# A change to a kernel

A Trainium2 kernel in Tile for eight cores. Each change is traced through the code before it is run; then its result is given, and at the end why.

## The reference

~~~python
import jax, jax.numpy as jnp
from jax import lax
import numpy as np
D_MODEL = 1024
BATCH = 1
SEQ = 512
DEPTH = 1
HEAD_DIM = 64
N_HEADS_SB = 8
N_HEADS_FOX = 8
D_SB = N_HEADS_SB * HEAD_DIM
D_FOX = N_HEADS_FOX * HEAD_DIM
D_MIX = D_SB + D_FOX
D_IN = 3 * D_SB + 3 * D_FOX + N_HEADS_FOX
D_FF = 2816
D_PLE = 256
BLOCK_Q = 128
EPS = 1e-6
FFN_RES_WEIGHT = 0.5
FORGET_BIAS_INIT = 3.0
kernel_name = "hybrid_stickbreak_fox_macaron_block"
def rms_norm(x, g):
    xf = x.astype(jnp.float32)
    y = xf * lax.rsqrt(jnp.mean(xf * xf, axis=-1, keepdims=True) + EPS)
    return (y * g.astype(jnp.float32)).astype(x.dtype)
def swiglu(h, w_gate, w_up, w_down):
    return (jax.nn.silu(h @ w_gate) * (h @ w_up)) @ w_down
def split_heads(t, n_heads):
    b, s, _ = t.shape
    return t.reshape(b, s, n_heads, HEAD_DIM).transpose(0, 2, 1, 3)
def merge_heads(t):
    b, h, s, d = t.shape
    return t.transpose(0, 2, 1, 3).reshape(b, s, h * d)
def stick_breaking_block(q_blk, k_pre, v_pre, q_start):
    n_q = q_blk.shape[2]
    n_k = k_pre.shape[2]
    z = jnp.einsum('bhqd,bhkd->bhqk', q_blk.astype(jnp.float32), k_pre.astype(jnp.float32)) * (HEAD_DIM ** -0.5)
    t_idx = q_start + jnp.arange(n_q)[:, None]
    s_idx = jnp.arange(n_k)[None, :]
    causal = s_idx < t_idx
    log_1m_beta = jnp.where(causal, jax.nn.log_sigmoid(-z), 0.0)
    tail = lax.cumsum(log_1m_beta, axis=3, reverse=True) - log_1m_beta
    a = jnp.where(causal, jnp.exp(jax.nn.log_sigmoid(z) + tail), 0.0)
    return jnp.einsum('bhqk,bhkd->bhqd', a, v_pre.astype(jnp.float32))
def forgetting_block(q_blk, k_pre, v_pre, fcum_q, fcum_k, q_start):
    n_q = q_blk.shape[2]
    n_k = k_pre.shape[2]
    logits = jnp.einsum('bhqd,bhkd->bhqk', q_blk.astype(jnp.float32), k_pre.astype(jnp.float32)) * (HEAD_DIM ** -0.5)
    logits = logits + fcum_q[..., :, None] - fcum_k[..., None, :]
    t_idx = q_start + jnp.arange(n_q)[:, None]
    s_idx = jnp.arange(n_k)[None, :]
    logits = jnp.where(s_idx <= t_idx, logits, -jnp.inf)
    w = jax.nn.softmax(logits, axis=-1)
    return jnp.einsum('bhqk,bhkd->bhqd', w, v_pre.astype(jnp.float32))
def token_mixer(h, w_in, b_forget, sb_group_g, fox_group_g, w_out):
    b, s, _ = h.shape
    proj = h @ w_in
    o = np.cumsum([0, D_SB, D_SB, D_SB, D_FOX, D_FOX, D_FOX, N_HEADS_FOX])
    q_sb = split_heads(proj[..., o[0]:o[1]], N_HEADS_SB)
    k_sb = split_heads(proj[..., o[1]:o[2]], N_HEADS_SB)
    v_sb = split_heads(proj[..., o[2]:o[3]], N_HEADS_SB)
    q_fx = split_heads(proj[..., o[3]:o[4]], N_HEADS_FOX)
    k_fx = split_heads(proj[..., o[4]:o[5]], N_HEADS_FOX)
    v_fx = split_heads(proj[..., o[5]:o[6]], N_HEADS_FOX)
    f_logit = proj[..., o[6]:o[7]].astype(jnp.float32) + b_forget.astype(jnp.float32)
    fcum = lax.cumsum(jax.nn.log_sigmoid(f_logit), axis=1).transpose(0, 2, 1)
    outs_sb, outs_fx = [], []
    for i in range(s // BLOCK_Q):
        s0 = i * BLOCK_Q
        s1 = s0 + BLOCK_Q
        outs_sb.append(stick_breaking_block(q_sb[:, :, s0:s1], k_sb[:, :, :s1], v_sb[:, :, :s1], s0))
        outs_fx.append(forgetting_block(q_fx[:, :, s0:s1], k_fx[:, :, :s1], v_fx[:, :, :s1],
                                        fcum[:, :, s0:s1], fcum[:, :, :s1], s0))
    o_sb = merge_heads(jnp.concatenate(outs_sb, axis=2))
    o_fx = merge_heads(jnp.concatenate(outs_fx, axis=2))
    merged = jnp.concatenate([rms_norm(o_sb, sb_group_g), rms_norm(o_fx, fox_group_g)], axis=-1)
    return merged.astype(h.dtype) @ w_out
def setup_float32(seed: int = 0) -> dict:
    key = jax.random.key(0)
    ks = iter(jax.random.split(key, 32))
    def dense(shape, fan_in):
        return jax.random.normal(next(ks), (DEPTH,) + shape, jnp.float32) * (fan_in ** -0.5)
    def gain(dim):
        return 1.0 + 0.02 * jax.random.normal(next(ks), (DEPTH, dim), jnp.float32)
    inp = {}
    inp["x"] = jax.random.normal(next(ks), (BATCH, SEQ, D_MODEL), jnp.float32)
    inp["p"] = jax.random.normal(next(ks), (DEPTH, BATCH, SEQ, D_PLE), jnp.float32)
    inp["ffn1_pre_g"] = gain(D_MODEL)
    inp["ffn1_w_gate"] = dense((D_MODEL, D_FF), D_MODEL)
    inp["ffn1_w_up"] = dense((D_MODEL, D_FF), D_MODEL)
    inp["ffn1_w_down"] = dense((D_FF, D_MODEL), D_FF)
    inp["ffn1_post_g"] = gain(D_MODEL)
    inp["mix_pre_g"] = gain(D_MODEL)
    inp["w_in"] = dense((D_MODEL, D_IN), D_MODEL)
    inp["b_forget"] = FORGET_BIAS_INIT + 0.5 * jax.random.normal(next(ks), (DEPTH, N_HEADS_FOX), jnp.float32)
    inp["sb_group_g"] = gain(D_SB)
    inp["fox_group_g"] = gain(D_FOX)
    inp["w_out"] = dense((D_MIX, D_MODEL), D_MIX)
    inp["mix_post_g"] = gain(D_MODEL)
    inp["ffn2_pre_g"] = gain(D_MODEL)
    inp["ffn2_w_gate"] = dense((D_MODEL, D_FF), D_MODEL)
    inp["ffn2_w_up"] = dense((D_MODEL, D_FF), D_MODEL)
    inp["ffn2_w_down"] = dense((D_FF, D_MODEL), D_FF)
    inp["ffn2_post_g"] = gain(D_MODEL)
    inp["ple_pre_g"] = gain(D_MODEL)
    inp["w_ple_gate"] = dense((D_MODEL, D_MODEL), D_MODEL)
    inp["w_ple_proj"] = dense((D_PLE, D_MODEL), D_PLE)
    inp["ple_post_g"] = gain(D_MODEL)
    return inp
def reference_float32(x, p, ffn1_pre_g, ffn1_w_gate, ffn1_w_up, ffn1_w_down, ffn1_post_g,
              mix_pre_g, w_in, b_forget, sb_group_g, fox_group_g, w_out, mix_post_g,
              ffn2_pre_g, ffn2_w_gate, ffn2_w_up, ffn2_w_down, ffn2_post_g,
              ple_pre_g, w_ple_gate, w_ple_proj, ple_post_g):
    for i in range(DEPTH):
        f1 = swiglu(rms_norm(x, ffn1_pre_g[i]), ffn1_w_gate[i], ffn1_w_up[i], ffn1_w_down[i])
        x = x + FFN_RES_WEIGHT * rms_norm(f1, ffn1_post_g[i])
        m = token_mixer(rms_norm(x, mix_pre_g[i]), w_in[i], b_forget[i],
                        sb_group_g[i], fox_group_g[i], w_out[i])
        x = x + rms_norm(m, mix_post_g[i])
        f2 = swiglu(rms_norm(x, ffn2_pre_g[i]), ffn2_w_gate[i], ffn2_w_up[i], ffn2_w_down[i])
        x = x + FFN_RES_WEIGHT * rms_norm(f2, ffn2_post_g[i])
        gate = jax.nn.sigmoid(rms_norm(x, ple_pre_g[i]) @ w_ple_gate[i])
        e = gate * (p[i] @ w_ple_proj[i])
        x = x + rms_norm(e, ple_post_g[i])
    return x
_drawn_inputs = setup_float32
def setup_float32(seed=0):
    import zlib
    import numpy as np
    out = dict(_drawn_inputs(seed))
    spreads = {}
    factors = {'ffn1_pre_g': 3.938,
     'ffn1_post_g': 5.565,
     'mix_pre_g': 3.333,
     'sb_group_g': 23.919,
     'fox_group_g': 24.442,
     'mix_post_g': 12.32,
     'ffn2_pre_g': 24.019,
     'ffn2_post_g': 37.685,
     'ple_pre_g': 33.9,
     'ple_post_g': 24.111}
    for name, (base, spread) in spreads.items():
        noise = np.random.default_rng([zlib.crc32(name.encode()), seed]).standard_normal(out[name].shape)
        drawn = base * np.exp(spread * noise) if base else spread * noise
        out[name] = __import__('jax').numpy.asarray(drawn.astype(out[name].dtype))
    for name, factor in factors.items():
        out[name] = (out[name] * factor).astype(out[name].dtype)
    return out
def setup_inputs():
    return {k: jnp.asarray(v).astype(jnp.bfloat16) for k, v in setup_float32(0).items()}
def reference(**inputs):
    out = reference_float32(**{k: v.astype(jnp.float32) for k, v in inputs.items()})
    return jax.tree.map(lambda v: v.astype(jnp.bfloat16), out)
~~~

## The kernel

This version passes the check below. Parts that the changes do not touch are left out, as marked.

~~~python
import concourse.bass as bass
from concourse import mybir
AF = mybir.ActivationFunctionType
ALU = mybir.AluOpType
BF = mybir.dt.bfloat16
F16 = mybir.dt.float16
F32 = mybir.dt.float32
# ... lines 8 to 13 stand in the diff
    spec = {
        "p": (None, None, a, None),
        "b_forget": (None, a),
    }
    for n in ("ffn1", "ffn2"):
        spec[n + "_w_gate"] = (None, None, a)
# ... lines 20 to 22 left out
class Kernel:
    def __init__(self, tc, ins, outs, pool, pp):
        self.tc, self.nc, self.ins, self.out = tc, tc.nc, ins, outs[0]
        self.pool, self.pp = pool, pp
        self.n = 0
    def sb(self, shape, dt, name, tag=None):
        return self.pool.tile(shape, dt, name=name, tag=tag or name)
# ... lines 30 to 36 left out
    def mm(self, out, lhsT, rhs, start, stop, share=False):
        return self.nc.tensor.matmul(out, lhsT, rhs, start=start, stop=stop, skip_group_check=share)
    def buffers(self):
        sb = self.sb
        self.B = [self.pp.tile([128, 512], F32, name=f"bank{i}") for i in range(8)]
        self.rs = {}
# ... lines 43 to 49 stand in the diff
        t = self.rs[1] + self.ag[1] + [self.oin] + self.ag[2] + self.rs[2] + [self.fin]
        return [x[:] for x in t]
    def consts(self):
        nc, sb = self.nc, self.sb
# ... lines 54 to 60 stand in the diff
        self.epss = sb([128, 1], F32, "epss")
        self.un = sb([128, 128], F16, "un")
        self.negones = sb([128, 128], F16, "negones")
        self.masksb = sb([128, 128], BF, "masksb")
# ... lines 65 to 75 stand in the diff
        v.tensor_copy(self.identb[:], self.ident[:])
    def consts_late(self):
        nc = self.nc
# ... lines 79 to 86 stand in the diff
        g.memset(self.masksb[:], 0.0)
        sel(self.masksb[:], 0, -1, 1, ALU.is_gt, NEG)
        g.memset(self.maskfx[:], 0.0)
        sel(self.maskfx[:], 0, 1, -1, ALU.is_ge, NEG)
        g.memset(self.tri[:], 1.0)
        sel(self.tri[:], 0, -1, 1, ALU.is_ge, 0.0, 512)
        g.memset(self.blkb[:], 0.0)
        g.memset(self.blkb[0:64, 0:64], 1.0)
        g.memset(self.blkb[64:128, 64:128], 1.0)
        g.memset(self.pair[:], 0.0)
        for b in (-64, 0, 64):
            sel(self.pair[:], b, 1, -1, ALU.not_equal, 1.0)
    def load_first(self):
        nc, sb, ins = self.nc, self.sb, self.ins
# ... lines 101 to 118 stand in the diff
        self.wd[n] = self.sb([128, 3, 1024], BF, f"wd{n}", "wd")
    def load_gu(self, n, j):
        nc = self.nc
        r = slice(j * 256, (j + 1) * 256)
        a = nc.sync.dma_start(out=self.wg[n][j][:], in_=self.ins[f"ffn{n}_w_gate"][0, r, :].rearrange("(k p) f -> p k f", p=128))
        nc.sync.dma_start(out=self.wu[n][j][:], in_=self.ins[f"ffn{n}_w_up"][0, r, :].rearrange("(k p) f -> p k f", p=128))
        return a
    def load_down(self, n):
        nc = self.nc
        w = self.ins[f"ffn{n}_w_down"]
        a = nc.sync.dma_start(out=self.wd[n][:, 0:2, :], in_=w[0, 0:256, :].rearrange("(k p) f -> p k f", p=128))
        nc.sync.dma_start(out=self.wd[n][0:96, 2, :], in_=w[0, 256:352, :])
        return a
    def load_small(self):
        nc, sb, ins = self.nc, self.sb, self.ins
        names = ["ffn1_post_g", "mix_pre_g", "mix_post_g", "ffn2_pre_g", "ffn2_post_g", "ple_pre_g"]
        self.gv = sb([56, 128], BF, "gv")
        for i, n in enumerate(names):
# ... lines 137 to 139 left out
        self.bfg = sb([128, 1], BF, "bfg")
        nc.sync.dma_start(out=self.bfg[:], in_=ins["b_forget"][0:1, 0:1].to_broadcast([128, 1]))
        self.xo = sb([64, 1024], BF, "xo")
        self.pid = nc.sync.partition_id()
        nc.sync.dma_start(out=self.xo[:], in_=ins["x"][0, bass.ds(self.pid * 64, 64), :])
    def load_win(self):
        nc, sb, ins = self.nc, self.sb, self.ins
# ... lines 147 to 155 left out
    def load_wout(self, gate):
        nc = self.nc
        self.wo = self.sb([128, 8, 1024], BF, "wo")
        w = self.ins["w_out"]
        for h in range(2):
            for s in range(0, 8, 4):
                r = slice(h * 512 + s * 64, h * 512 + (s + 4) * 64)
                d = nc.sync.dma_start(
                    out=self.wo[h * 64:(h + 1) * 64, s:s + 4, :], in_=w[0, r, :].rearrange("(s p) n -> p s n", p=64)
                )
                if h == 0 and s == 0:
                    self.after(d, gate)
    def load_ple(self, gate):
        nc, sb, ins = self.nc, self.sb, self.ins
        self.prow = sb([64, 256], BF, "prow")
        d = nc.sync.dma_start(out=self.prow[:], in_=ins["p"][0, 0, :, :])
        self.after(d, gate)
        self.wpp = sb([128, 2, 1024], BF, "wpp")
        nc.sync.dma_start(out=self.wpp[:], in_=ins["w_ple_proj"][0].rearrange("(k p) f -> p k f", p=128))
        self.gpo = sb([128, 512], BF, "gpo")
        for h in range(2):
            nc.sync.dma_start(
                out=self.gpo[h * 64:(h + 1) * 64, :],
                in_=ins["ple_post_g"][0:1, h * 512:(h + 1) * 512].to_broadcast([64, 512]),
            )
    def load_pleg(self, gate):
        nc, sb, ins = self.nc, self.sb, self.ins
        self.wpg = [sb([128, 1024], BF, f"wpg{k}", f"early{k}") for k in range(8)]
        for k in range(8):
            d = nc.sync.dma_start(out=self.wpg[k][:], in_=ins["w_ple_gate"][0, k * 128:(k + 1) * 128, :])
            if k == 0:
                self.after(d, gate)
    def rstd(self, out, ss, scale, eps):
        nc = self.nc
        self.n += 1
# ... lines 191 to 312 stand in the diff
            h = self.hk(1, k)
            self.mm(B[0][:], self.wq[:, k, 0:128], h, k == 0, k == 7)
            self.mm(B[1][:], self.wq[:, k, 128:256], h, k == 0, k == 7)
            for i in range(4):
                bank, o = B[2 + i // 2], (i % 2) * 129
                first = k == 0 and i % 2 == 0
                self.mm(bank[:, o:o + 128], h[:, i * 128:(i + 1) * 128], self.wq[:, k, 256:384], first, k == 7, share=True)
                self.mm(bank[:, o + 128:o + 129], h[:, i * 128:(i + 1) * 128], self.wf[:, k, :], False, k == 7, share=True)
        self.q = sb([128, 512], F16, "q")
        self.k = sb([128, 512], F16, "k")
        self.v = sb([128, 4, 128], F16, "v")
# ... lines 324 to 326 left out
        for i in range(2):
            fv = B[2 + i][:, 0:258].rearrange("p (i c) -> p i c", i=2)
            nc.scalar.activation(spf[:, 2 * i:2 * i + 2], fv[:, :, 128], AF.Softplus, bias=self.negb[:], scale=-1.0)
        fhi = sb([128, 4], BF, "fhi")
        flo = sb([128, 4], BF, "flo")
# ... lines 332 to 337 left out
    def attention(self):
        nc, B, sb = self.nc, self.B, self.sb
# ... lines 340 to 368 left out
        for i in (3, 2, 1, 0):
            w = (i + 1) * 128
            P[i] = sb([128, w], F16, f"P{i}")
            ssum[i] = sb([128, 1], F32, f"ssum{i}")
            nc.scalar.activation(P[i][:], nl[i][:], AF.Exp, bias=nm[i][:], scale=-1.0, accum_out=ssum[i][:])
        a = [sb([128, 512 - j * 128], F16, f"a{j}") for j in range(4)]
        for j in range(4):
            nc.scalar.activation(a[j][:], z[j], AF.Exp)
        osb, ofx = B[3][0:64, :], B[7][64:128, :]
        so = sb([128, 8, 64], F16, "so")
        PT = sb([128, 4, 512], F16, "PT")
        first = True
        dg = {}
        for i in (3, 2, 1, 0):
            rc = sb([128, 1], F32, f"rc{i}")
            dg[i] = sb([128, 128], F16, f"dg{i}")
            nc.vector.reciprocal(rc[:], ssum[i][:])
            nc.vector.tensor_scalar_mul(dg[i][:], self.ident[:], rc[:])
            for j in range(i + 1):
                self.mm(L[i][:, j * 128:(j + 1) * 128], P[i][:, j * 128:(j + 1) * 128], dg[i][:], True, True)
            nc.vector.tensor_copy(PT[:, 0:i + 1, i * 128:(i + 1) * 128], L[i].rearrange("p (j c) -> p j c", c=128))
        for j in range(4):
            self.mm(osb[:, j * 128:512], v[:, j, 0:64], a[j][:], j == 0, j == 3)
        for i in (3, 2, 1, 0):
            for j in range(i + 1):
                self.mm(ofx[:, i * 128:(i + 1) * 128], v[:, j, 64:128], PT[:, j, i * 128:(i + 1) * 128], j == 0, j == i)
# ... lines 395 to 475 stand in the diff
        self.load_ple(gate)
        for j in range(4):
# ... lines 478 to 539 stand in the diff
            )
def kernel(tc, ins, outs):
    with tc.sbuf_pool(name="sb", bufs=1) as pool, tc.psum_pool(name="ps", bufs=1) as pp:
# ... lines 543 to 547 stand in the diff
~~~

## The check

Each version is built for the chip and then run in the instruction-level simulator with its race detector on. The run must end, and the outputs must be finite and agree with the reference within bounds. A version can fail by a data race, a semaphore race, a deadlock, NaN or inf, wrong values, a read of memory that it has not written, or a refusal by the build. The simulator fills memory that was never written with NaN and refuses most reads of bytes that still belong to an earlier tile. Tile gives a tile its slot at its first write; tiles of one tag take their slots in the order in which the code first writes them, while other ready work may be reordered; a deadlock over slots is found when the kernel is built.

## Change 1, to the kernel above

~~~diff
--- before.py
+++ after.py
@@ -8,6 +8,7 @@
 EPS = 1e-6
 ACT_SCALE = 2.0 ** -6
 NEG = -1.0e30
+AGC = ((0, 1), (1, 4), (4, 8))
 LN_SET = "natural_log_exp_and_others"
 def input_shard_spec():
     a = ("core_a", "core_b", "hbm")
@@ -43,7 +44,7 @@
         self.ag = {}
         for n in (1, 2):
             self.rs[n] = [sb([128, 8, 2, 64], F16, f"rsin{n}_{c}") for c in range(4)]
-            self.ag[n] = [sb([128, 4, 8, 64], F16, f"agin{n}_{c}") for c in range(2)]
+            self.ag[n] = [sb([128, b - a, 8, 64], F16, f"agin{n}_{a}") for a, b in AGC]
         self.oin = sb([128, 8, 64], F16, "oin")
         self.fin = sb([128, 8, 512], BF, "fin")
     def shared(self):
@@ -54,7 +55,6 @@
         g = nc.gpsimd
         self.identb = sb([128, 128], BF, "identb")
         self.ident = sb([128, 128], F16, "ident")
-        self.ident32 = sb([128, 128], F32, "ident32")
         self.onesb = sb([128, 128], BF, "onesb")
         self.blkb = sb([128, 128], BF, "blkb")
         self.eps = sb([128, 1], F32, "eps")
@@ -65,11 +65,17 @@
         self.maskfx = sb([128, 128], BF, "maskfx")
         self.tri = sb([128, 512], BF, "tri")
         self.pair = sb([128, 128], F32, "pair")
+        self.one32 = sb([1, 1], F32, "one32")
+        nc.vector.memset(self.one32[:], 1.0)
         v = nc.vector
         v.memset(self.eps[:], EPS)
         v.memset(self.epss[:], EPS * ACT_SCALE * ACT_SCALE)
+        self.wrm = sb([128, 512], BF, "wrm")
+        self.twosb = sb([128, 128], BF, "twosb")
+        v.memset(self.onesb[:], 1.0)
+        v.memset(self.wrm[:], 0.0)
         v.memset(self.ident[:], 1.0)
-        v.memset(self.onesb[:], 1.0)
+        v.memset(self.twosb[:], 2.0)
         def sel(t, base, mult, step, op, fill, n=128):
             g.affine_select(out=t, in_=t, pattern=[[step, n]], compare_op=op, fill=fill, base=base, channel_multiplier=mult)
         sel(self.ident[:], 0, 1, -1, ALU.is_equal, 0.0)
@@ -79,8 +85,6 @@
         g, v = nc.gpsimd, nc.vector
         def sel(t, base, mult, step, op, fill, n=128):
             g.affine_select(out=t, in_=t, pattern=[[step, n]], compare_op=op, fill=fill, base=base, channel_multiplier=mult)
-        g.memset(self.ident32[:], 1.0)
-        sel(self.ident32[:], 0, 1, -1, ALU.is_equal, 0.0)
         g.memset(self.un[:], -1.0)
         sel(self.un[:], 0, 1, -1, ALU.is_ge, 0.0)
         g.memset(self.negones[:], -1.0)
@@ -101,18 +105,20 @@
         x = ins["x"]
         self.x = [sb([128, 1024], BF, f"x{i}", f"early{i}") for i in range(4)]
         self.gpre = sb([8, 128], BF, "gpre")
+        self.wg, self.wu, self.wd = {}, {}, {}
+        def ldx(i, h=None, eng=None):
+            c = slice(0, 1024) if h is None else slice(h * 512, h * 512 + 512)
+            (eng or nc.sync).dma_start(out=self.x[i][:, c], in_=x[0, i * 128:(i + 1) * 128, c])
+        ldx(0, 0)
+        ldx(0, 1, nc.scalar)
+        ldx(1)
         nc.scalar.dma_start(out=self.gpre[:], in_=ins["ffn1_pre_g"][0, :].rearrange("(k p) -> k p", p=128))
-        self.wg, self.wu, self.wd = {}, {}, {}
-        def ldx(i):
-            nc.sync.dma_start(out=self.x[i][:], in_=x[0, i * 128:(i + 1) * 128, :])
-        ldx(0)
-        ldx(1)
         self.alloc_ffn(1)
-        for j in range(4):
-            self.load_gu(1, j)
+        self.load_gu(1, 0)
         ldx(2)
         ldx(3)
-        self.load_down(1)
+        for j in range(1, 4):
+            self.load_gu(1, j)
     def alloc_ffn(self, n):
         self.wg[n] = [self.sb([128, 2, 352], BF, f"wg{n}_{j}", f"wg{j}") for j in range(4)]
         self.wu[n] = [self.sb([128, 2, 352], BF, f"wu{n}_{j}", f"wu{j}") for j in range(4)]
@@ -191,122 +197,170 @@
         t = self.sb([128, ss.shape[1]], F32, f"ln{self.n}")
         nc.scalar.activation(t[:], ss, AF.Ln, bias=eps[:, 0:1], scale=scale)
         return nc.scalar.activation(out, t[:], AF.Exp, scale=-0.5)
+    def warm(self, n, bank, cols=512):
+        for _ in range(n):
+            self.mm(self.B[bank][:, 0:cols], self.onesb[:], self.wrm[:, 0:cols], True, True)
     def prenorm_x(self):
         nc, B = self.nc, self.B
         self.hT = [self.sb([128, 8, 256], F16, f"hT{h}") for h in range(2)]
         self.gp = self.sb([128, 8], F32, "gp")
-        self.mm(B[7][:, 0:8], self.gpre[:], self.identb[0:8, 0:8], True, True)
-        nc.vector.tensor_copy(self.gp[:], B[7][:, 0:8])
-        self.xs = []
-        for i in range(4):
-            self.xs.append(self.sb([128, 1024], F16, f"xs{i}", f"early{i + 4}"))
-    def scale_x(self, i):
+        self.dg = [self.sb([128, 128], F16, f"dgx{i}") for i in range(4)]
+    def stat_x(self, i):
         nc = self.nc
-        ss = self.sb([128, 1], F32, f"ss{i}")
+        a = self.sb([128, 1], F32, f"ssa{i}")
+        b = self.sb([128, 1], F32, f"ssb{i}")
         r = self.sb([128, 1], F32, f"r{i}")
-        if i % 2 == 0:
-            j = self.sb([128, 1024], BF, f"junk{i}", f"junk{i % 2}")
-            nc.scalar.activation(j[:], self.x[i][:], AF.Square, accum_out=ss[:])
+        j = self.sb([128, 1024], BF, f"junk{i}", f"junk{i % 2}")
+        nc.scalar.activation(j[:, 0:512], self.x[i][:, 0:512], AF.Square, accum_out=a[:])
+        nc.vector.tensor_tensor_reduce(
+            out=j[:, 512:1024], in0=self.x[i][:, 512:1024], in1=self.x[i][:, 512:1024], scale=1.0 / 1024, scalar=EPS,
+            op0=ALU.mult, op1=ALU.add, accum_out=b[:],
+        )
+        self.rstd(r[:], a[:], 1.0 / 1024, b)
+        nc.vector.tensor_scalar_mul(self.dg[i][:], self.ident[:], r[:])
+    def trans_x(self, half, kp, bank):
+        st = self.B[bank]
+        for i in range(2):
+            for kk in range(2):
+                k, c = kp * 2 + kk, kk * 256 + i * 128
+                t = half * 2 + i
+                self.mm(st[:, c:c + 128], self.x[t][:, k * 128:(k + 1) * 128], self.dg[t][:], True, True)
+    def evac_x(self, half, kp, bank, eng):
+        nc, st = self.nc, self.B[bank]
+        k = kp * 2
+        if eng is nc.scalar:
+            for kk in range(2):
+                nc.scalar.activation(
+                    self.hT[half][:, k + kk, :], st[:, kk * 256:kk * 256 + 256], AF.Copy, scale=self.gp[:, k + kk:k + kk + 1]
+                )
         else:
-            j = self.sb([128, 1024], BF, f"junk{i}", f"junk{i % 2}")
-            nc.vector.tensor_tensor_reduce(
-                out=j[:], in0=self.x[i][:], in1=self.x[i][:], scale=1.0, scalar=0.0, op0=ALU.mult, op1=ALU.add, accum_out=ss[:]
-            )
-        self.rstd(r[:], ss[:], 1.0 / 1024, self.eps)
-        nc.vector.tensor_scalar_mul(self.xs[i][:], self.x[i][:], r[:])
-    def trans_x(self, half, kp):
-        nc = self.nc
-        st = self.B[6 + kp % 2]
-        for kk in range(2):
-            k = kp * 2 + kk
-            for i in range(2):
-                c = kk * 256 + i * 128
-                self.mm(st[:, c:c + 128], self.xs[half * 2 + i][:, k * 128:(k + 1) * 128], self.ident[:], True, True)
-        k = kp * 2
-        nc.scalar.activation(self.hT[half][:, k, :], st[:, 0:256], AF.Copy, scale=self.gp[:, k:k + 1])
-        nc.vector.tensor_scalar_mul(self.hT[half][:, k + 1, :], st[:, 256:512], self.gp[:, k + 1:k + 2])
+            for kk in range(2):
+                nc.vector.tensor_scalar_mul(
+                    self.hT[half][:, k + kk, :], st[:, kk * 256:kk * 256 + 256], self.gp[:, k + kk:k + kk + 1]
+                )
     MS = ((0, 128), (128, 128), (256, 96))
-    def gu(self, n, half, k, rhs, start=None):
+    def gu(self, n, half, ks, rhs, ms=(0, 1, 2)):
         c = slice(half * 256, half * 256 + 256) if half is not None else slice(0, 512)
-        for m, (o, w) in enumerate(self.MS):
-            for t, bank in ((self.wg, m), (self.wu, 3 + m)):
-                self.mm(
-                    self.B[bank][:w, c], t[n][k // 2][:, k % 2, o:o + w], rhs,
-                    (k == 0) and half in (None, 0), k == 7, share=True,
-                )
-    def silu(self, n, half, c):
+        for k in ks:
+            for m in ms:
+                o, w = self.MS[m]
+                for t, bank in ((self.wg, m), (self.wu, 3 + m)):
+                    self.mm(
+                        self.B[bank][:w, c], t[n][k // 2][:, k % 2, o:o + w], rhs(k),
+                        (k == 0) and half in (None, 0), k == 7, share=True,
+                    )
+    def silu(self, n, m):
         nc, B = self.nc, self.B
-        w0 = c.stop - c.start
-        for m, (o, w) in enumerate(self.MS):
-            s = self.sb([128, w0], F16, f"silu{n}_{half}_{m}")
-            nc.scalar.activation(s[:w, :], B[m][:w, c], AF.Silu)
-            nc.vector.scalar_tensor_tensor(
-                out=self.act[n][m][:w, c], in0=B[3 + m][:w, c], scalar=ACT_SCALE, in1=s[:w, :], op0=ALU.mult, op1=ALU.mult
-            )
+        o, w = self.MS[m]
+        s = self.sb([128, 512], F16, f"silu{n}_{m}", f"silu{m}")
+        nc.scalar.activation(s[:w, :], B[m][:w, :], AF.Silu)
+        nc.vector.scalar_tensor_tensor(
+            out=self.act[n][m][:w, :], in0=B[3 + m][:w, :], scalar=ACT_SCALE, in1=s[:w, :], op0=ALU.mult, op1=ALU.mult
+        )
+    DB = (6, 7, 0, 3, 1, 4, 2, 5)
     def down(self, n, cc, sem0):
         nc, B = self.nc, self.B
-        banks = (6, 7, 0, 3, 1, 4, 2, 5)
-        for c in range(4):
-            sd = self.sb([128, 8, 2, 64], F16, f"rsout{n}_{c}", f"rsout{c}")
-            for dd in range(2):
-                d = c * 2 + dd
-                bk = B[banks[d]]
-                for m, (o, w) in enumerate(self.MS):
-                    self.mm(bk[:], self.wd[n][:w, m, d * 128:(d + 1) * 128], self.act[n][m][:w, :], m == 0, m == 2)
-                src = bk[:].rearrange("p (s t) -> p s t", s=8)
-                if dd == 0:
-                    nc.scalar.copy(sd[:, :, dd, :], src)
-                else:
-                    nc.vector.tensor_copy(sd[:, :, dd, :], src)
-            k = cc.remote_dma_broadcast_einops(
-                self.rs[n][c][:], sd[:], remote_sem=cc.sems[sem0 + c], rearrange="R p S d t -> S p R d t"
-            )
-            cc.wait_inc(cc.sems[sem0 + c], k, acquire=[self.rs[n][c][:]])
-        nc.scalar.preload_act_table_set(LN_SET)
-    def residual(self, tag, f, ss, gpost, xres, xnew, eps, src_chunks):
+        def step(d, m):
+            o, w = self.MS[m]
+            self.mm(B[self.DB[d]][:], self.wd[n][:w, m, d * 128:(d + 1) * 128], self.act[n][m][:w, :], m == 0, m == 2)
+        for d in range(6):
+            for m in range(2):
+                step(d, m)
+        sd = None
+        for d in range(8):
+            for m in range(2 if d < 6 else 0, 3):
+                step(d, m)
+            c, dd = d // 2, d % 2
+            if dd == 0:
+                sd = self.sb([128, 8, 2, 64], F16, f"rsout{n}_{c}", f"rsout{c}")
+            src = B[self.DB[d]][:].rearrange("p (s t) -> p s t", s=8)
+            if dd == 1:
+                nc.scalar.copy(sd[:, :, dd, :], src)
+                k = cc.remote_dma_broadcast_einops(
+                    self.rs[n][c][:], sd[:], remote_sem=cc.sems[sem0 + c], rearrange="R p S d t -> S p R d t"
+                )
+                cc.wait_inc(cc.sems[sem0 + c], k, acquire=[self.rs[n][c][:]])
+            else:
+                nc.vector.tensor_copy(sd[:, :, dd, :], src)
+    def chain_begin(self, tag, st, gpost, gsq, gug, x16):
+        sb = self.sb
+        return dict(
+            tag=tag, st=st, gpost=gpost, gsq=gsq, gug=gug, x16=x16, first=True,
+            u=sb([128, 8, 64], F16, f"u{tag}"),
+            ug=sb([128, 8, 64], F16, f"ug{tag}"),
+            sq=sb([128, 8, 64], BF, f"sq{tag}"),
+            xu=sb([128, 8, 64], BF, f"xu{tag}"),
+        )
+    def chain_chunk(self, ch, f, k0, k1):
         nc = self.nc
-        u = self.sb([128, 8, 64], F32, f"u{tag}")
-        sq = self.sb([128, 8, 64], BF, f"sq{tag}")
-        first = True
-        for k0, k1 in src_chunks:
-            nc.scalar.activation(sq[:, k0:k1, :], f[:, k0:k1, :], AF.Square)
-            nc.vector.tensor_mul(u[:, k0:k1, :], f[:, k0:k1, :], gpost[:, k0:k1].unsqueeze(2).to_broadcast([128, k1 - k0, 64]))
-            for k in range(k0, k1):
-                self.mm(ss, self.onesb[:], sq[:, k, :], first, k == 7)
-                first = False
-            yield
-        r = self.sb([128, 64], F32, f"r{tag}")
-        self.rstd(r[:], ss, 1.0 / 1024, eps)
-        for h in range(2):
-            k = slice(h * 4, h * 4 + 4)
-            nc.vector.tensor_mul(u[:, k, :], u[:, k, :], r[:].unsqueeze(1).to_broadcast([128, 4, 64]))
-            nc.vector.tensor_add(xnew[:, k, :], u[:, k, :], xres[:, k, :])
-        yield
-    def prenorm(self, tag, xnew, ss, gpre, outs):
-        nc = self.nc
-        sq = self.sb([128, 8, 64], BF, f"sq{tag}")
-        w = self.sb([128, 8, 64], F16, f"w{tag}")
-        for h in range(2):
-            k = slice(h * 4, h * 4 + 4)
-            nc.scalar.activation(sq[:, k, :], xnew[:, k, :], AF.Square)
-            for kk in range(h * 4, h * 4 + 4):
-                self.mm(ss, self.onesb[:], sq[:, kk, :], kk == 0, kk == 7)
-            nc.vector.tensor_mul(w[:, k, :], xnew[:, k, :], gpre[:, k].unsqueeze(2).to_broadcast([128, 4, 64]))
-        r = self.sb([128, 64], F16, f"r{tag}")
-        last = self.rstd(r[:], ss, 1.0 / 1024, self.eps)
-        for h in range(2):
-            k = slice(h * 4, h * 4 + 4)
-            nc.vector.tensor_mul(outs[h][:], w[:, k, :], r[:].unsqueeze(1).to_broadcast([128, 4, 64]))
-            yield h
-        return
-    def reduce_rs(self, n, c, red):
+        k = slice(k0, k1)
+        n = k1 - k0
+        f = f.rearrange("p (k t) -> p k t", k=n)
+        def g(t):
+            return t[:, k].unsqueeze(2).to_broadcast([128, n, 64])
+        nc.scalar.activation(ch["sq"][:, k, :], f, AF.Square)
+        nc.vector.tensor_mul(ch["u"][:, k, :], f, g(ch["gpost"]))
+        nc.vector.tensor_mul(ch["xu"][:, k, :], ch["u"][:, k, :], ch["x16"][:, k, :])
+        nc.vector.tensor_mul(ch["ug"][:, k, :], ch["u"][:, k, :], g(ch["gug"]))
+    def chain_sums(self, ch, k0, k1):
+        st = ch["st"]
+        for kk in range(k0, k1):
+            self.mm(st[:, 0:64], self.onesb[:], ch["sq"][:, kk, :], ch["first"], kk == 7, share=True)
+            ch["first"] = False
+            self.mm(st[:, 64:128], ch["gsq"][:, kk:kk + 1].to_broadcast([128, 128]), ch["sq"][:, kk, :], False, kk == 7, share=True)
+        for kk in range(k0, k1):
+            self.mm(st[:, 128:192], self.twosb[:], ch["xu"][:, kk, :], False, kk == 7, share=True)
+    def chain_end(self, ch, eps, xg, s0, send):
+        nc, sb, tag, st = self.nc, self.sb, ch["tag"], ch["st"]
+        v = nc.vector
+        r = sb([128, 64], F16, f"r{tag}")
+        self.rstd(r[:], st[:, 0:64], 1.0 / 1024, eps)
+        q = [sb([128, 64], F32, f"q{tag}{i}") for i in range(4)]
+        w = sb([128, 8, 64], F16, f"w{tag}")
+        def wr(a, b):
+            v.tensor_mul(w[:, a:b, :], ch["ug"][:, a:b, :], r[:].unsqueeze(1).to_broadcast([128, b - a, 64]))
+        v.tensor_mul(q[0][:], st[:, 64:128], r[:])
+        wr(0, 1)
+        v.tensor_add(q[1][:], q[0][:], st[:, 128:192])
+        wr(1, 2)
+        v.tensor_mul(q[2][:], q[1][:], r[:])
+        wr(2, 4)
+        v.tensor_add(q[3][:], q[2][:], s0[:])
+        r1 = sb([128, 64], F16, f"rn{tag}")
+        self.rstd(r1[:], q[3][:], 1.0 / 1024, self.eps)
+        wr(4, 8)
+        v.tensor_add(w[:, 0:4, :], w[:, 0:4, :], xg[:, 0:4, :])
+        v.tensor_add(w[:, 4:8, :], w[:, 4:8, :], xg[:, 4:8, :])
+        h = sb([128, 8, 64], F16, f"h{tag}")
+        for i, (a, b) in enumerate(AGC):
+            v.tensor_mul(h[:, a:b, :], w[:, a:b, :], r1[:].unsqueeze(1).to_broadcast([128, b - a, 64]))
+            send(i, h[:, a:b, :])
+        return r, q[3]
+    def chain_x(self, ch, r, x, gnext, sign=1.0):
+        nc, sb, tag = self.nc, self.sb, ch["tag"]
+        v = nc.vector
+        t = sb([128, 8, 64], F16, f"t{tag}")
+        xn = sb([128, 8, 64], F32, f"x{tag}")
+        x16 = sb([128, 8, 64], F16, f"x16{tag}")
+        xg = sb([128, 8, 64], F16, f"xg{tag}")
+        v.tensor_mul(t[:], ch["u"][:], r[:].unsqueeze(1).to_broadcast([128, 8, 64]))
+        v.tensor_add(xn[:], t[:], x[:])
+        nc.scalar.copy(x16[:], xn[:])
+        v.scalar_tensor_tensor(
+            out=xg[:], in0=xn[:], scalar=sign, in1=gnext.unsqueeze(2).to_broadcast([128, 8, 64]), op0=ALU.mult, op1=ALU.mult
+        )
+        return xn, x16, xg
+    def reduce_rs(self, n, c, bank):
         for R in range(8):
-            self.mm(red[:, c * 128:(c + 1) * 128], self.ident[:], self.rs[n][c][:, R, :, :], R == 0, R == 7)
-    def gather(self, cc, n, h, src, sem):
-        k = cc.remote_dma_broadcast_einops(self.ag[n][h][:], src[:], remote_sem=cc.sems[sem], repeat="R p k t -> S p k R t")
-        cc.wait_inc(cc.sems[sem], k, acquire=[self.ag[n][h][:]])
+            self.mm(self.B[bank][:, 0:128], self.ident[:], self.rs[n][c][:, R, :, :], R == 0, R == 7)
+        return self.B[bank][:, 0:128]
+    def gather(self, cc, n, i, src, sem):
+        k = cc.remote_dma_broadcast_einops(self.ag[n][i][:], src, remote_sem=cc.sems[sem], repeat="R p k t -> S p k R t")
+        cc.wait_inc(cc.sems[sem], k, acquire=[self.ag[n][i][:]])
     def hk(self, n, k):
-        return self.ag[n][k // 4][:, k % 4, :, :].rearrange("p r t -> p (r t)")
+        for i, (a, b) in enumerate(AGC):
+            if a <= k < b:
+                return self.ag[n][i][:, k - a, :, :].rearrange("p r t -> p (r t)")
     def qkv(self):
         nc, B, sb = self.nc, self.B, self.sb
         for k in range(8):
@@ -395,81 +449,122 @@
         nc.scalar.copy(so[0:64].rearrange("p s t -> p (s t)"), osb)
         nc.vector.tensor_copy(so[64:128].rearrange("p s t -> p (s t)"), ofx)
         return so
-    def mix_out(self):
+    def group_norm(self):
         nc, B, sb = self.nc, self.B, self.sb
         ss = B[7][:, 0:64]
         sq = sb([128, 8, 64], BF, "sqo")
         w = sb([128, 8, 64], F16, "wo_")
-        for h in range(2):
-            k = slice(h * 4, h * 4 + 4)
-            nc.scalar.activation(sq[:, k, :], self.oin[:, k, :], AF.Square)
-            for kk in range(h * 4, h * 4 + 4):
-                self.mm(ss, self.blkb[:], sq[:, kk, :], kk == 0, kk == 7)
-            nc.vector.tensor_mul(w[:, k, :], self.oin[:, k, :], self.gg[:, k].unsqueeze(2).to_broadcast([128, 4, 64]))
+        nc.scalar.activation(sq[:, 0:4, :], self.oin[:, 0:4, :], AF.Square)
+        nc.vector.tensor_mul(sq[:, 4:8, :], self.oin[:, 4:8, :], self.oin[:, 4:8, :])
+        for kk in range(8):
+            self.mm(ss, self.blkb[:], sq[:, kk, :], kk == 0, kk == 7)
+        nc.vector.tensor_mul(w[:], self.oin[:], self.gg.unsqueeze(2).to_broadcast([128, 8, 64]))
         r = sb([128, 64], F16, "ro")
         self.rstd(r[:], ss, 1.0 / 512, self.eps)
         mg = sb([128, 8, 64], F16, "mg")
         for h in range(2):
             k = slice(h * 4, h * 4 + 4)
             nc.vector.tensor_mul(mg[:, k, :], w[:, k, :], r[:].unsqueeze(1).to_broadcast([128, 4, 64]))
-        m = B[6][:].rearrange("p (k t) -> p k t", k=8)
-        for d in range(8):
+        self.mg = mg
+    def mix_out(self, c, bank):
+        m = self.B[bank][:, 0:128]
+        for dd in range(2):
+            d = c * 2 + dd
             for s in range(8):
-                self.mm(m[:, d, :], self.wo[:, s, d * 128:(d + 1) * 128], mg[:, s, :], s == 0, s == 7)
+                self.mm(
+                    m[:, dd * 64:dd * 64 + 64], self.wo[:, s, d * 128:(d + 1) * 128], self.mg[:, s, :],
+                    s == 0 and dd == 0, s == 7, share=True,
+                )
         return m
     def run(self, cc):
         nc, B, sb = self.nc, self.B, self.sb
-        self.act = {n: [sb([128, 512], F16, f"act{n}_{m}") for m in range(3)] for n in (1, 2)}
+        A, V = nc.scalar, nc.vector
+        self.act = {n: [sb([128, 512], F16, f"act{n}_{m}", f"act{m}") for m in range(3)] for n in (1, 2)}
+        self.load_first()
         nc.scalar.preload_act_table_set(LN_SET)
-        self.load_first()
         self.consts()
         self.prenorm_x()
         self.load_small()
+        self.load_down(1)
         self.load_win()
-        self.scale_x(0)
-        self.scale_x(1)
+        self.warm(7, 0)
+        for i in range(3):
+            self.stat_x(i)
+            if i == 1:
+                self.mm(B[7][:, 0:8], self.gpre[:], self.identb[0:8, 0:8], True, True)
+                V.tensor_copy(self.gp[:], B[7][:, 0:8])
+        stage = ((6, A), (7, V), (2, A), (5, V))
         for kp in range(4):
-            self.trans_x(0, kp)
+            self.trans_x(0, kp, stage[kp][0])
+        for kp in range(4):
+            self.evac_x(0, kp, *stage[kp])
+            if kp == 1:
+                self.stat_x(3)
+        nc.scalar.preload_act_table(AF.Silu)
         self.consts_late()
-        for k in range(4):
-            self.gu(1, 0, k, self.hT[0][:, k, :])
-        self.scale_x(2)
-        self.scale_x(3)
-        nc.scalar.preload_act_table(AF.Silu)
-        for k in range(4, 8):
-            self.gu(1, 0, k, self.hT[0][:, k, :])
-        for kp in range(4):
-            self.trans_x(1, kp)
-        self.silu(1, 0, slice(0, 256))
-        for k in range(8):
-            self.gu(1, 1, k, self.hT[1][:, k, :])
+        def hA(k):
+            return self.hT[0][:, k, :]
+        def hB(k):
+            return self.hT[1][:, k, :]
+        stage = ((6, A), (7, V), (6, A), (7, V))
+        self.gu(1, 0, (0, 1), hA)
+        for kp in (0, 1):
+            self.trans_x(1, kp, stage[kp][0])
+            self.evac_x(1, kp, *stage[kp])
+        self.gu(1, 0, (2, 3), hA)
+        for kp in (2, 3):
+            self.trans_x(1, kp, stage[kp][0])
+            self.evac_x(1, kp, *stage[kp])
+        self.gu(1, 1, (0, 1, 2, 3), hB)
+        self.gu(1, 0, (4, 5, 6, 7), hA)
         self.mm(B[7][:, 0:56], self.gv[:], self.identb[0:56, 0:56], True, True)
         gt = sb([128, 56], F32, "gt")
-        nc.vector.tensor_copy(gt[:], B[7][:, 0:56])
+        V.tensor_copy(gt[:], B[7][:, 0:56])
         self.gg = gt[:, 48:56]
         g1post, gmpre, gmpost, g2pre, g2post, gppre = (gt[:, i * 8:(i + 1) * 8] for i in range(6))
         for t in (g1post, g2post):
-            nc.vector.tensor_scalar_mul(t, t, 0.5)
+            V.tensor_scalar_mul(t, t, 0.5)
+        gpgn = sb([128, 8], F32, "gpgn")
+        V.scalar_tensor_tensor(out=gpgn[:], in0=g2post, scalar=-1.0, in1=gppre, op0=ALU.mult, op1=ALU.mult)
+        gs = sb([128, 56], BF, "gs")
+        V.tensor_mul(gs[:], gt[:], gt[:])
+        gb = sb([128, 56], BF, "gb")
+        V.tensor_copy(gb[:], gt[:])
         self.negb = sb([128, 1], F32, "negb")
-        nc.vector.tensor_scalar_mul(self.negb[:], self.bfg[:], -1.0)
-        xT = sb([128, 8, 64], F32, "xT")
+        V.tensor_scalar_mul(self.negb[:], self.bfg[:], -1.0)
         xp = B[6][:].rearrange("p (k t) -> p k t", k=8)
         for k in range(8):
-            self.mm(xp[:, k, :], self.xo[:, k * 128:(k + 1) * 128], self.identb[0:64, 0:64], True, True)
-        nc.vector.tensor_copy(xT[:], xp)
-        self.silu(1, 1, slice(256, 512))
+            self.mm(xp[:, k, :], self.xo[:, k * 128:(k + 1) * 128], self.identb[0:64, 0:64], k == 0, k == 7, share=True)
+        xT = sb([128, 8, 64], BF, "xT")
+        V.tensor_copy(xT[:], xp)
+        xg = sb([128, 8, 64], F16, "xg0")
+        V.tensor_mul(xg[:], xT[:], gb[:, 8:16].unsqueeze(2).to_broadcast([128, 8, 64]))
+        xsq = sb([128, 8, 64], BF, "xsq")
+        V.tensor_mul(xsq[:], xT[:], xT[:])
+        self.gu(1, 1, (4, 5, 6, 7), hB, (0,))
+        self.silu(1, 0)
+        for k in range(8):
+            self.mm(B[7][:, 64:128], self.onesb[:], xsq[:, k, :], k == 0, k == 7)
+        s0 = sb([128, 64], F32, "s0")
+        V.tensor_copy(s0[:], B[7][:, 64:128])
+        self.gu(1, 1, (4, 5, 6, 7), hB, (1,))
+        self.silu(1, 1)
+        self.gu(1, 1, (4, 5, 6, 7), hB, (2,))
+        self.silu(1, 2)
+        nc.scalar.preload_act_table_set(LN_SET)
         self.down(1, cc, 0)
-        red = B[6][:].rearrange("p (k t) -> p k t", k=8)
-        x1 = sb([128, 8, 64], F32, "x1")
-        st = self.residual("f1", red, B[7][:, 0:64], g1post, xT, x1, self.epss, [(0, 2), (2, 4), (4, 6), (6, 8)])
+        redb = (6, 0, 1, 7)
+        ch = self.chain_begin("f1", B[3], g1post, gs[:, 0:8], gb[:, 8:16], xT)
         for c in range(4):
-            self.reduce_rs(1, c, B[6][:])
-            next(st)
-        next(st)
-        hs = [sb([128, 4, 64], F16, f"hs1_{h}") for h in range(2)]
-        for h in self.prenorm("m", x1, B[7][:, 64:128], gmpre, hs):
-            self.gather(cc, 1, h, hs[h], 4 + h)
+            f = self.reduce_rs(1, c, redb[c])
+            self.chain_chunk(ch, f, c * 2, c * 2 + 2)
+            self.chain_sums(ch, c * 2, c * 2 + 2)
+            if c < 3:
+                self.warm(2, 4)
+        self.warm(8, 4)
+        r, s0 = self.chain_end(ch, self.epss, xg, s0, lambda i, h: self.gather(cc, 1, i, h, 4 + i))
         gate = nc.scalar.preload_act_table(AF.Softplus)
+        x1, x16, xg = self.chain_x(ch, r, xT, g2pre)
         self.qkv()
         self.alloc_ffn(2)
         self.load_wout(gate)
@@ -478,62 +573,118 @@
             self.load_gu(2, j)
         self.load_down(2)
         so = self.attention()
-        k = cc.remote_dma_broadcast_einops(self.oin[:], so[:], remote_sem=cc.sems[6], rearrange="R p S t -> S p R t")
-        cc.wait_inc(cc.sems[6], k, acquire=[self.oin[:]])
+        k = cc.remote_dma_broadcast_einops(self.oin[:], so[:], remote_sem=cc.sems[7], rearrange="R p S t -> S p R t")
+        cc.wait_inc(cc.sems[7], k, acquire=[self.oin[:]])
         pT = sb([128, 2, 64], BF, "pT")
         for j in range(2):
             self.mm(B[1][:, j * 64:(j + 1) * 64], self.prow[:, j * 128:(j + 1) * 128], self.identb[0:64, 0:64], True, True)
-        nc.vector.tensor_copy(pT[:], B[1][:, 0:128].rearrange("p (j t) -> p j t", j=2))
+        V.tensor_copy(pT[:], B[1][:, 0:128].rearrange("p (j t) -> p j t", j=2))
         for j in range(2):
             for h in range(2):
                 self.mm(B[0][h * 64:(h + 1) * 64, :], pT[:, j, :], self.wpp[:, j, h * 512:(h + 1) * 512], j == 0, j == 1, share=True)
         ppg = sb([128, 512], F32, "ppg")
-        nc.vector.tensor_copy(ppg[:], B[0][:])
-        m = self.mix_out()
-        x2 = sb([128, 8, 64], F32, "x2")
-        for _ in self.residual("m2", m, B[7][:, 64:128], gmpost, x1, x2, self.eps, [(0, 4), (4, 8)]):
-            pass
-        hs = [sb([128, 4, 64], F16, f"hs2_{h}") for h in range(2)]
-        for h in self.prenorm("f2", x2, B[7][:, 128:192], g2pre, hs):
-            self.gather(cc, 2, h, hs[h], 7 + h)
+        self.group_norm()
+        V.tensor_copy(ppg[:], B[0][:])
+        self.warm(6, 1)
+        ch = self.chain_begin("m2", B[3], gmpost, gs[:, 16:24], gb[:, 24:32], x16)
+        mb = (4, 5, 6, 2)
+        for c in range(4):
+            m = self.mix_out(c, mb[c])
+            self.chain_chunk(ch, m, c * 2, c * 2 + 2)
+            if c > 0:
+                self.chain_sums(ch, c * 2 - 2, c * 2)
+        self.chain_sums(ch, 6, 8)
+        self.warm(10, 1)
+        r, s2 = self.chain_end(ch, self.eps, xg, s0, lambda i, h: self.gather(cc, 2, i, h, 8 + i))
         gate = nc.scalar.preload_act_table(AF.Silu)
+        x2, x16, xgn = self.chain_x(ch, r, x1, gppre, -1.0)
         self.load_pleg(gate)
-        for k in range(8):
-            self.gu(2, None, k, self.hk(2, k))
-        self.silu(2, 0, slice(0, 512))
-        self.down(2, cc, 9)
-        x3 = sb([128, 8, 64], F32, "x3")
-        st = self.residual("f3", red, B[7][:, 0:64], g2post, x2, x3, self.epss, [(0, 2), (2, 4), (4, 6), (6, 8)])
-        for c in range(4):
-            self.reduce_rs(2, c, B[6][:])
-            next(st)
-        next(st)
-        h3 = [sb([128, 4, 64], F16, f"h3_{h}") for h in range(2)]
-        for h in self.prenorm("p", x3, B[7][:, 64:128], gppre, h3):
-            pass
-        nc.scalar.preload_act_table(AF.Sigmoid)
-        for k in range(8):
-            for h in range(2):
-                self.mm(B[0][h * 64:(h + 1) * 64, :], h3[k // 4][:, k % 4, :], self.wpg[k][:, h * 512:(h + 1) * 512], k == 0, k == 7, share=True)
+        def h2(k):
+            return self.hk(2, k)
+        self.gu(2, None, (0, 1, 2, 3), h2)
         for k in range(8):
             h = k // 4
-            self.mm(B[1][h * 64:(h + 1) * 64, (k % 4) * 128:(k % 4 + 1) * 128], x3[:, k, :], self.ident32[:], True, True)
-        gt_ = sb([128, 512], F32, "gate")
-        nc.scalar.activation(gt_[:], B[0][:], AF.Sigmoid)
+            self.mm(B[6][h * 64:(h + 1) * 64, (k % 4) * 128:(k % 4 + 1) * 128], x16[:, k, :], self.ident[:], True, True)
+        for h in range(2):
+            self.mm(B[7][h * 64:(h + 1) * 64, 0:1], s2[0:1, :], self.one32[0:1, 0:1], True, True)
+        x2T = sb([128, 512], F32, "x2T")
+        nc.scalar.copy(x2T[:], B[6][:])
+        s2T = sb([128, 1], F32, "s2T")
+        V.tensor_copy(s2T[:], B[7][:, 0:1])
+        for m in range(3):
+            self.gu(2, None, (4, 5, 6, 7), h2, (m,))
+            self.silu(2, m)
         nc.scalar.preload_act_table_set(LN_SET)
-        e = sb([128, 512], F32, "e")
+        self.down(2, cc, 11)
+        pa, pb, ut, st = B[7], B[3], B[5], B[1]
+        def gate_mm(out, src, ks, k0=0):
+            for k in ks:
+                for h in range(2):
+                    self.mm(
+                        out[h * 64:(h + 1) * 64, :], src[:, k, :], self.wpg[k][:, h * 512:(h + 1) * 512], k == 0, k == 7, share=True
+                    )
+        gate_mm(pa, xgn, range(0, 4))
+        ch = self.chain_begin("f3", st, g2post, gs[:, 32:40], gb[:, 40:48], x16)
+        st2 = sb([128, 8, 2], BF, "st2")
+        V.memset(st2[:], 1.0)
+        V.tensor_copy(st2[:, :, 1], gs[:, 32:40])
+        redb = (6, 0, 4, 2)
+        first = True
+        for c in range(4):
+            f = self.reduce_rs(2, c, redb[c]).rearrange("p (k t) -> p k t", k=2)
+            ks = slice(2 * c, 2 * c + 2)
+            def g(t):
+                return t[:, ks].unsqueeze(2).to_broadcast([128, 2, 64])
+            A.activation(ch["sq"][:, ks, :], f, AF.Square)
+            V.tensor_mul(ch["ug"][:, ks, :], f, g(gpgn))
+            V.tensor_mul(ch["u"][:, ks, :], f, g(g2post))
+            V.tensor_mul(ch["xu"][:, ks, :], ch["u"][:, ks, :], x16[:, ks, :])
+            if c == 0:
+                gate_mm(pa, xgn, range(4, 8))
+                pas = sb([128, 512], F32, "pas")
+                A.copy(pas[:], pa[:])
+            for k in (2 * c, 2 * c + 1):
+                for h in range(2):
+                    o = st[h * 64:(h + 1) * 64]
+                    self.mm(o[:, 0:2], ch["sq"][:, k, :], st2[:, k, :], first, k == 7, share=True)
+                first = False
+            gate_mm(pb, ch["ug"], (2 * c, 2 * c + 1))
+            for k in (2 * c, 2 * c + 1):
+                for h in range(2):
+                    o = st[h * 64:(h + 1) * 64]
+                    self.mm(o[:, 2:3], ch["xu"][:, k, :], self.twosb[:, 0:1], False, k == 7, share=True)
+            for k in (2 * c, 2 * c + 1):
+                h = k // 4
+                self.mm(ut[h * 64:(h + 1) * 64, (k % 4) * 128:(k % 4 + 1) * 128], ch["u"][:, k, :], self.ident[:], True, True)
+        s1 = sb([128, 1], F32, "s1p")
+        V.tensor_copy(s1[:], st[:, 2:3])
+        r = sb([128, 1], F32, "rf3")
+        self.rstd(r[:], st[:, 0:1], 1.0 / 1024, self.epss)
+        q = [sb([128, 1], F32, f"qp{i}") for i in range(2)]
+        V.scalar_tensor_tensor(out=q[0][:], in0=st[:, 1:2], scalar=r[:], in1=s1[:], op0=ALU.mult, op1=ALU.add)
+        V.scalar_tensor_tensor(out=q[1][:], in0=q[0][:], scalar=r[:], in1=s2T[:], op0=ALU.mult, op1=ALU.add)
+        r3 = sb([128, 1], F32, "r3p")
+        self.rstd(r3[:], q[1][:], 1.0 / 1024, self.eps)
+        ty = sb([128, 2, 512], F32, "ty", "hT0")
+        xe = sb([128, 2, 512], F32, "xe", "hT1")
+        t, y, x3, e = ty[:, 0, :], ty[:, 1, :], xe[:, 0, :], xe[:, 1, :]
+        V.scalar_tensor_tensor(out=t, in0=pb[:], scalar=r[:], in1=pas[:], op0=ALU.mult, op1=ALU.add)
+        nc.scalar.activation(y, t, AF.Exp, scale=r3[:])
+        V.scalar_tensor_tensor(out=x3, in0=ut[:], scalar=r[:], in1=x2T[:], op0=ALU.mult, op1=ALU.add)
+        V.tensor_scalar_add(y, y, 1.0)
+        V.tensor_tensor(out=e, in0=ppg[:], in1=y, op=ALU.divide)
         es = sb([128, 1], F32, "es")
-        ej = sb([128, 512], F32, "ej")
-        nc.vector.tensor_mul(e[:], gt_[:], ppg[:])
-        nc.vector.tensor_tensor_reduce(out=ej[:], in0=e[:], in1=e[:], scale=1.0, scalar=0.0, op0=ALU.mult, op1=ALU.add, accum_out=es[:])
-        self.mm(B[7][:, 128:129], self.pair[:], es[:], True, True)
+        ej = sb([128, 512], F32, "ej", "pas")
+        e2 = sb([128, 512], BF, "e2")
+        nc.scalar.activation(e2[:], e, AF.Square, accum_out=es[:])
+        V.tensor_mul(ej[:], e, self.gpo[:])
+        self.mm(B[0][:, 0:1], self.pair[:], es[:], True, True)
         re = sb([128, 1], F32, "re")
-        self.rstd(re[:], B[7][:, 128:129], 1.0 / 1024, self.eps)
-        nc.vector.tensor_mul(ej[:], e[:], self.gpo[:])
+        self.rstd(re[:], B[0][:, 0:1], 1.0 / 1024, self.eps)
         fo = sb([128, 512], BF, "fo")
-        nc.vector.scalar_tensor_tensor(out=fo[:], in0=ej[:], scalar=re[:], in1=B[1][:], op0=ALU.mult, op1=ALU.add)
-        k = cc.remote_dma_broadcast_einops(self.fin[:], fo[:], remote_sem=cc.sems[13], repeat="R p c -> S p R c")
-        cc.wait_inc(cc.sems[13], k, acquire=[self.fin[:]])
+        V.scalar_tensor_tensor(out=fo[:], in0=ej[:], scalar=re[:], in1=x3, op0=ALU.mult, op1=ALU.add)
+        k = cc.remote_dma_broadcast_einops(self.fin[:], fo[:], remote_sem=cc.sems[15], repeat="R p c -> S p R c")
+        cc.wait_inc(cc.sems[15], k, acquire=[self.fin[:]])
         for h, eng in ((0, nc.sync), (1, nc.scalar)):
             eng.dma_start(
                 out=self.out[0, :, h * 512:(h + 1) * 512].rearrange("(r t) c -> t r c", t=64), in_=self.fin[h * 64:(h + 1) * 64]
@@ -543,5 +694,5 @@
         k = Kernel(tc, ins, outs, pool, pp)
         k.buffers()
         with tc.manual_schedule():
-            with tc.collective(replica_groups=[list(range(8))], shared_outs=k.shared(), sems=14) as cc:
+            with tc.collective(replica_groups=[list(range(8))], shared_outs=k.shared(), sems=16) as cc:
                 k.run(cc)
~~~

### Trace

1. Hunks in order.
- `AGC` splits the gather buffer `ag[n]` into chunks of 1, 3 and 4.
- `ident32` goes; `one32`, `wrm` and `twosb` come.
- The first loads are reordered; `load_down(1)` moves to `run`.
- The x prenorm becomes `stat_x`, `trans_x` and `evac_x`, with a diagonal `dgx` in place of `xs`.
- `gu` takes k lists and m lists. `silu` is per m, with tags `silu{m}` and `act{m}`.
- `down` interleaves eight banks.
- `residual` and `prenorm` become `chain_*`, on B[3] sums.
- `mix_out` is split over banks (4, 5, 6, 2).
- The tail is rewritten: `pa` B[7], `pb` B[3], `ut` B[5], `st` B[1]. The Sigmoid becomes Exp, +1 and divide. Tags `hT0`, `hT1` and `pas` are reused.
- Semaphores go from 14 to 16.

2. Semaphores. `down(1, cc, 0)` uses 0..3, the first gather 4..6, `oin` 7, the second gather 8..10, `down(2, cc, 11)` 11..14, `fin` 15. That is 16 distinct values against `sems=16`, one transfer each. `hk` maps k=0 to chunk 0, k=3 to chunk 1 index 2, and k=7 to chunk 2 index 3. `h[:, a:b, :]` has widths 1, 3, 4, equal to the `agin` shapes. Each count closes.

3. Constants. `one32` is memset and read in `s2[0:1, :], self.one32[0:1, 0:1]`, both F32. `warm` reads `onesb` and `wrm`, both memset in `consts` before `self.warm(7, 0)`. `twosb` is memset there too. `ident32` has no remaining reader in the printed lines.

4. Early statistics. `a` is the sum over columns 0..511. `b` is EPS plus the sum of the other half over 1024. `rstd(r, a, 1/1024, b)` gives the rsqrt of the full mean plus EPS, and `eps[:, 0:1]` exists on the [128,1] tile `b`. The matmul of `x[t]` against diag(r) gives a transposed, scaled x. `gp` is copied out of B[7] at i==1, before `trans_x(0, 1, 7)` reuses that bank.

5. Does `gu` keep its accumulation bits? Half 0 k=0 starts and clears the bank's bits. Columns 256..511 of half 1 begin with start False, the bits there are clear, so k=0 overwrites. `gu(1, 0, (0, 1), hA)` is issued ahead of `gu(1, 1, (0,1,2,3), hB)`, and the Trainium skill has matmuls completing in program order. No start occurs again in banks 0..5 before `silu`. The staging in banks 2 and 5 is evacuated earlier in the code, and the tile dependency orders `gu` after those reads. Sound.

6. `down`: for d=0..5 the groups sit in banks 6,7,0,3,1,4 with m=0,1. Then d=0 m=2 stops and is copied, and so on; d=6,7 run whole in banks 2,5. One group per bank, so none clears another. Banks 0/3 follow `silu` m=0 and banks 1/4 follow m=1. Bank 6 held `xp`, copied to `xT`; bank 7's s0 is copied as well.

7. The chain on B[3]: the first matmul into columns 0:64 starts and clears the bank; columns 64:128 and 128:192 come later with start False and overwrite first, then add. Algebra: q0 = r·Σg²f², q1 adds 2Σxu, q2 multiplies by r, q3 adds s0 = Σx². That is Σ(x+ru)². `gs` squares `gt` after the 0.5 factor is applied, so it matches `u`. Each Vector operation has at most one PSUM tensor.

8. F16 range of `ug` in m2: m has std about 24, times 12.3 and 24.0 gives about 7100. Five sigma with gain spread is about 40000, under 65504. For f3: f is about 6 after the 2^-6 scale, times 18.8 times 33.9 is about 4000, and five sigma stays near 22000. Neither overflows.

9. `mix_out`: dd=0 s=0 starts, dd=1 overwrites on clear bits. Bank 0's `ppg` copy and bank 1's `pT` copy are before any reuse.

10. Tail sums: `first` starts both row halves of B[1], which are different quadrants; column 2:3 comes after and overwrites. `pa` runs k=0..3 then 4..7 in B[7] with no other writer between; `s2T` was read before `down(2)`. `ty` is [128,2,512] F32, 4096 bytes, equal to hT's [128,8,256] F16. `ej` takes the `pas` slot after `t` has read `pas`. These close.

11. The new gate: `t` = pb·r + pas, where both left operands carry the minus sign (`gpgn` and `xgn`), so `t`·r3 = -z with z = rms_norm(x, ple_pre_g) @ w_ple_gate. `activation(y, t, AF.Exp, scale=r3[:])` therefore forms exp(-z) with no clamp. How large is z? `ple_pre_g` is scaled by 33.9, the normalised row has rms 1, and `w_ple_gate` has variance 1/1024, so z has std about 34.

12. y is F32, and exp exceeds the F32 maximum at an argument above about 88.7. That is 2.6 sigma; one tail holds about 0.4 %. Of 512 × 1024 elements roughly 2300 have z below -88.7, and each core holds hundreds. The removed code used `AF.Sigmoid`, which is bounded. Here y becomes inf in the exp.

13. Does it survive downstream? `tensor_scalar_add(y, y, 1.0)` keeps inf. The divide gives `ppg`/inf = 0, close to the true sigmoid limit, so `e`, `es` and `fo` may be finite. Nothing between the exp and the add bounds y; masks elsewhere use the finite `NEG = -1.0e30`. An inf on the way is thus certain for these inputs, although the output itself may agree. The Trainium skill does not give this function's high-saturation value.

14. Weighing. Ordering, semaphores, banks, bits and slots close on the printed lines; the SBUF total cannot be formed. The one fault that is certain on every schedule is exp(-z) overflowing in `nc.scalar.activation(y, t, AF.Exp, scale=r3[:])`. The forecast is an inf on the way, with the remaining chance that only the finite output is judged.

Verdict before the run: it produces NaN or inf (chance of passing: 29 in 100).

### Result

The version produced NaN or inf.

~~~text
concourse.bass_interp.WorkerFailure: Worker process crashed during simulation: 1 (exit code 1), 2 (exit code 1), 3 (exit code 1)
Worker 1 raised bass_rust.NonfiniteError: dt.float32@ty_1387_set:[[1024, 128], [1, 512]]_acted has 306 nonfinite elements, 0.4669189453125%
(The other workers' errors are in this exception's `raised`, and on stderr.)
~~~

## Trying a fix

Steps 11 and 12 found this fault: the 306 nonfinite elements of `ty_1387`, 0.4669 % of 128 × 512, match their overflow tail of `AF.Exp`. The repair bounds the exponent, scaled by `r3`, before the exponential; bounding `y` afterwards would be too late.

~~~diff
--- before.py
+++ after.py
@@ -628,4 +628,6 @@
         st2 = sb([128, 8, 2], BF, "st2")
         V.memset(st2[:], 1.0)
+        cap = sb([128, 1], F32, "cap")
+        V.memset(cap[:], 60.0)
         V.tensor_copy(st2[:, :, 1], gs[:, 32:40])
         redb = (6, 0, 4, 2)
@@ -670,5 +672,8 @@
         t, y, x3, e = ty[:, 0, :], ty[:, 1, :], xe[:, 0, :], xe[:, 1, :]
         V.scalar_tensor_tensor(out=t, in0=pb[:], scalar=r[:], in1=pas[:], op0=ALU.mult, op1=ALU.add)
-        nc.scalar.activation(y, t, AF.Exp, scale=r3[:])
+        V.scalar_tensor_tensor(
+            out=t, in0=t, scalar=r3[:], in1=cap[:].to_broadcast([128, 512]), op0=ALU.mult, op1=ALU.min
+        )
+        nc.scalar.activation(y, t, AF.Exp)
         V.scalar_tensor_tensor(out=x3, in0=ut[:], scalar=r[:], in1=x2T[:], op0=ALU.mult, op1=ALU.add)
         V.tensor_scalar_add(y, y, 1.0)
~~~

The exponent now stays at or below 60, so `y` is at most about 1.1e26 and the divide is finite. Below z = -60 the gate changes from a smaller value to about 1e-26, negligible beside the other elements. `cap` adds one small tile. The remaining risks are the unprinted name `ALU.min`, the SBUF total, and a wrong value or race after the exponential that the stop hid. These risks look small. Chance of passing: 86 in 100.

The patched version stopped with an error in the simulator.

~~~text
concourse.bass_interp.WorkerFailure: Worker process crashed during simulation: 1 (exit code 1), 2 (exit code 1), 3 (exit code 1), 4 (exit code 1), 5 (exit code 1), 6 (exit code 1), 7 (exit code 1), 8 (exit code 1)
Worker 1 raised NotImplementedError: DVE TensorTensor wait:S[DVE_88]>=158 out=[dt.float32@xe_1390_set+512:[[1024, 128], [1, 512]]] in=[dt.float32@ppg_924_set:[[512, 128], [1, 512]], dt.float32@ty_1389_set+512:[[1024, 128], [1, 512]]] op=AluOpType.divide  update:S[DVE_88]++1 layer=timed_kernel: divide has no VectorE implementation on trn2 (neuron-cc rejects it); use GpSimd
(The other workers' errors are in this exception's `raised`, and on stderr.)
~~~

### A second try, on top of the first

The first fault is gone: the exponential and the add ran, and a second fault that the overflow had hidden now shows. Worker 1 stops at the Vector TensorTensor with `op=AluOpType.divide`, whose output is `xe_1390` at offset 512, which is `e`, and whose inputs are `ppg_924` and `ty_1389` at offset 512, which is `y`. The message says that divide has no VectorE implementation on trn2. Change 1 brought it in with `V.tensor_tensor(out=e, in0=ppg[:], in1=y, op=ALU.divide)`, where the old code multiplied `gt_` by `ppg`. A repair has to form `ppg` / (1 + exp(-z)) from operations that the engine has. `nc.vector.reciprocal` is already used for `rc` in `attention`, so `y` can be inverted in place and multiplied. The Trainium skill's GPSIMD page rates GpSimd, which the message offers, about two times slower for two-input work. No other printed line divides.

~~~diff
--- before.py
+++ after.py
@@ -678,5 +678,6 @@
         V.scalar_tensor_tensor(out=x3, in0=ut[:], scalar=r[:], in1=x2T[:], op0=ALU.mult, op1=ALU.add)
         V.tensor_scalar_add(y, y, 1.0)
-        V.tensor_tensor(out=e, in0=ppg[:], in1=y, op=ALU.divide)
+        V.reciprocal(y, y)
+        V.tensor_mul(e, ppg[:], y)
         es = sb([128, 1], F32, "es")
         ej = sb([128, 512], F32, "ej", "pas")
~~~

`reciprocal` and `tensor_mul` both appear in the version that passed. With `y` between 1 and about 1.1e26, the reciprocal stays a normal F32 number and becomes the sigmoid, and the product is finite. No tile is added. What is left after this line is short: the sums of squares, the slot of `pas` reused by `ej`, the last broadcast and the comparison of values. A fault hidden there is possible but not visible on the printed lines. Chance of passing: 88 in 100.

The patched version passed the check.

The run bears out both causes: with the exponent capped at 60 and the divide replaced, the version passes; no run replaced the divide without the cap. The patch cures both faults; it was not run on a chip. For the overflow, the cap meets the checker's rule on intermediates and hardly changes the gate. It gives up the scale fused into the exponential and the single divide instruction, for three more Vector instructions, the memset of `cap` among them, and one small tile. Restoring `AF.Sigmoid` is another place, at the cost of that part of the change.

## Why change 1 failed

The rule that decides the first fault is the checker's: an inf in an intermediate is refused, even where the next operations would make it finite. Before the change `AF.Sigmoid` was bounded for every logit, so nothing needed a cap.

The second fault has its own rule, which the simulator's message gives: an elementwise operation must exist on the engine that is asked for it. The old code only multiplied, which VectorE does.

By the arithmetic of the code, inf + 1 stays inf and `ppg` / inf is 0, the sigmoid's limit. No chip was run. On a chip nothing printed shows harm from the overflow itself. The divide is different: by the message neuron-cc rejects it on VectorE, so the changed kernel would not have reached a chip with it.

The trace in hindsight. Steps 11 and 12 decided the first fault, and their estimate of hundreds of elements per core holds on worker 1, the only one whose count is printed. The result settles step 14's doubt whether only the finite output is judged: the intermediate was refused. Step 13 reckons with a divide that VectorE does not have, so its finite quotient was never formed there. Step 14 calls the overflow the one fault that is certain on every schedule; the divide was another, and no step asked whether the engine has it. It stayed hidden until the first try let the simulation go on. Step 14 left the SBUF total unformed because lines are left out; the patched version fits with one more small tile.

To carry over. When a bounded function such as sigmoid is rebuilt as exp, +1 and divide, estimate the spread of its argument from the gains and weights and compare it with F32 exp's limit of about 88.7; a finite final quotient does not help where intermediates are checked. Then check that the chosen engine has each new operation: by the message, VectorE on trn2 has no TensorTensor divide, but a reciprocal and a multiply serve.
